# A change to a kernel

A Trainium2 kernel in raw Bass for eight cores. Each change is traced through the code before it is run; then its result is given, and at the end why.

## The inputs

From the reference program:

~~~python
D_MODEL = 1024
BATCH = 8
SEQ = 2048
DEPTH = 1
DEC_BATCH = 128
DEC_SEQ = 8
PAST_LEN = 16384
MIX_WIDTH = D_MODEL
SGU_WIDTH = MIX_WIDTH // 2
SGU_GROUPS = 8
SGU_GROUP_DIM = SGU_WIDTH // SGU_GROUPS
SGU_CHUNK = 128
RET_WIDTH = MIX_WIDTH - SGU_WIDTH
RET_HEADS = 4
RET_DK = RET_WIDTH // RET_HEADS
RET_DV = RET_WIDTH // RET_HEADS
RET_CHUNK = 128
ROPE_THETA = 10000.0
PLE_DIM = 256
RMS_EPS = 1e-6
LN_EPS = 1e-5
IN_WIDTH = 3 * SGU_WIDTH + RET_HEADS * (2 * RET_DK + 2 * RET_DV)
def setup_inputs(seed: int = 0) -> dict:
    key = jax.random.key(seed)
    ks = jax.random.split(key, 16)
    f32 = jnp.float32
    nrm = lambda k, shape, s: jax.random.normal(k, shape, f32) * s
    return {
        "x_prompt": nrm(ks[0], (BATCH, SEQ, D_MODEL), 1.0),
        "x_sample": nrm(ks[1], (DEC_BATCH, DEC_SEQ, D_MODEL), 1.0),
        "state_ret": nrm(ks[2], (DEPTH, DEC_BATCH, RET_HEADS, RET_DK, RET_DV), 0.5),
        "p_prompt": nrm(ks[3], (DEPTH, BATCH, SEQ, PLE_DIM), 1.0),
        "p_sample": nrm(ks[4], (DEPTH, DEC_BATCH, DEC_SEQ, PLE_DIM), 1.0),
        "w_in": nrm(ks[5], (DEPTH, D_MODEL, IN_WIDTH), D_MODEL ** -0.5),
        "w_out": nrm(ks[6], (DEPTH, MIX_WIDTH, D_MODEL), MIX_WIDTH ** -0.5),
        "norm_pre": 1.0 + nrm(ks[7], (DEPTH, D_MODEL), 0.05),
        "norm_post": 1.0 + nrm(ks[8], (DEPTH, D_MODEL), 0.05),
        "sgu_w": nrm(ks[9], (DEPTH, SGU_GROUPS, SGU_CHUNK, SGU_CHUNK), SGU_CHUNK ** -0.5),
        "sgu_b": 1.0 + nrm(ks[10], (DEPTH, SGU_GROUPS, SGU_CHUNK), 0.1),
        "sgu_ln": 1.0 + nrm(ks[11], (DEPTH, SGU_WIDTH), 0.05),
        "ret_gn": 1.0 + nrm(ks[12], (DEPTH, RET_HEADS * RET_DV), 0.05),
        "w_ple_proj": nrm(ks[13], (DEPTH, PLE_DIM, D_MODEL), PLE_DIM ** -0.5),
        "w_ple_gate": nrm(ks[14], (DEPTH, D_MODEL, D_MODEL), D_MODEL ** -0.5),
    }
~~~

## The kernel

This version passes the check below. Parts that the changes do not touch are left out, as marked.

~~~python
import numpy as np
from contextlib import ExitStack
import concourse.bass as bass
import concourse.mybir as mybir
from concourse.bass_utils import run_bass_kernel_spmd
F32 = mybir.dt.float32
BF16 = mybir.dt.bfloat16
ALU = mybir.AluOpType
AF = mybir.ActivationFunctionType
NCORES = 8
D = 1024
SEQ = 2048
NCH = 16
INW = 3584
PLE = 256
PAST = 16384
RMS_EPS = 1e-6
LN_EPS = 1e-5
GAM = [1.0 - 2.0 ** (-5.0 - h) for h in range(4)]
NSLOT = 4
SPOS = 7
NPOS = NCH + 1
TILE = list(range(NCH))
TILE.insert(SPOS, NCH)
SU, SV, SG, ZQ, ZK, ZV, RG = 0, 1, 2, 3, 4, 5, 6
Z_ORDER = ([(p, ZQ) for p in range(4)] + [(p, ZK) for p in range(4)] + [(p, SV) for p in range(4)]
# ... lines 27 to 29 left out
Z_AT = {b: i for i, b in enumerate(Z_ORDER)}
Z_DONE = {SU: "z_su", SV: "z_sv", SG: "z_sg", ZQ: "z_q", ZK: "z_k", ZV: "z_v", RG: "z_rg"}
Z_FREE = {SU: "su", SV: "sv", SG: "sg", ZQ: "rotq", ZK: "rotk", ZV: "vb", RG: "g2"}
W_BLOCKS = [ZQ, ZK, SV, SU, ZV, RG, SG]
CF = {}
# ... lines 35 to 39 left out
CF_W = _off
def _host_consts():
    cf = np.zeros((128, CF_W), np.float32)
    def put(name, arr):
        o, w = CF[name]
        cf[:, o:o + w] = np.asarray(arr, np.float64).reshape(128, w).astype(np.float32)
# ... lines 46 to 64 left out
    def rope(pos):
        ang = pos.astype(np.float64)[:, None] * inv[None, :]
        c, s = np.cos(ang), np.sin(ang)
        return np.concatenate([c, c, -s, s], axis=1).astype(np.float32)
    rope_all = np.concatenate([rope(np.arange(SEQ)).reshape(NCH, 128, 256), rope(PAST + t8)[None]], axis=0)
    return cf, np.ascontiguousarray(rope_all)
NSTG = 7
STG_NAMES = ([("w", nb, c) for nb in W_BLOCKS[:5] for c in range(4)] + ["wsT"]
             + [("w", nb, c) for nb in W_BLOCKS[5:] for c in range(4)])
PLAIN_NAMES = [("wout", k) for k in range(8)] + [("wgate", k) for k in range(8)] + [("wple", k) for k in range(2)] + ["wsTs"]
SLOT_OF = {n: i % NSTG for i, n in enumerate(STG_NAMES)}
SLOT_OF.update({n: (len(STG_NAMES) + 2 + i) % 5 for i, n in enumerate(PLAIN_NAMES)})
SLOT_LIST = [[n for n in STG_NAMES + PLAIN_NAMES if SLOT_OF[n] == i] for i in range(NSTG)]
SLOT_USE = {n: j + 1 for names in SLOT_LIST for j, n in enumerate(names)}
W_AT = {(nb, c): 4 * i + c + 1 for i, nb in enumerate(W_BLOCKS) for c in range(4)}
PLAIN_AT = {n: 29 + (i // 2) for i, n in enumerate(PLAIN_NAMES[:18])}
XT_USE0 = len(SLOT_LIST[4]) - 3
def prompt_tiles(pos):
    return pos + 1 if pos < SPOS else pos
def build_program():
    nc = bass.Bass("TRN2", target_bir_lowering=False, dynamic_dma_scratch_size=1024)
    def din(name, shape):
        return nc.dram_tensor(name, list(shape), F32, kind="ExternalInput").ap()
    def dout(name, shape):
        return nc.dram_tensor(name, list(shape), F32, kind="ExternalOutput").ap()
# ... lines 90 to 92 left out
    st_in = din("st", [16, 4, 128, 128])
# ... lines 94 to 110 left out
    st = ExitStack()
    with st:
        def sb(name, shape, dt=F32):
            return st.enter_context(nc.sbuf_tensor("s_" + name, list(shape), dt))
        def psum(name, shape, dt=F32):
            return st.enter_context(nc.psum_tensor("ps_" + name, list(shape), dt))
# ... lines 117 to 124 left out
        dd = sb("dd", [128, 4, 128])
# ... lines 126 to 133 left out
        mhalf = sb("mhalf", [128, 4])
        X = [sb("x%d" % i, [128, D]) for i in range(NSLOT)]
        A = [sb("xt%d" % i, [128, 8, 128], BF16) for i in range(NSLOT)]
        QK = [sb("qk%d" % i, [128, 8, 128], BF16) for i in range(NSLOT)]
        VX = [sb("vx%d" % i, [128, 512], BF16) for i in range(NSLOT)]
        KRB = [sb("kr%d" % i, [128, 512], BF16) for i in range(NSLOT)]
        SUB = [sb("su%d" % i, [128, 512]) for i in range(NSLOT)]
        PT = [sb("pt%d" % i, [128, 2, 128], BF16) for i in range(NSLOT)]
        RP = [sb("rope%d" % i, [128, 256]) for i in range(NSLOT)]
        QR = [sb("qr%d" % i, [128, 512], BF16) for i in range(NSLOT)]
        VB = [sb("vb%d" % i, [128, 512], BF16) for i in range(2)]
        VH = [sb("vh%d" % i, [128, 512], BF16) for i in range(2)]
        SC = [sb("sc%d" % i, [128, 4, 128], BF16) for i in range(2)]
        TMP = [sb("tmp%d" % i, [128, 512]) for i in range(6)]
        BA = [sb("ba%d" % i, [128, 1024]) for i in range(2)]
# ... lines 149 to 151 left out
        ZZ = psum("z", [128, 1024])
        TT = psum("t", [128, 512])
        GG = psum("g", [128, 2560])
        PTv = TT[:].bitcast(BF16).rearrange("p (k n) -> p k n", k=8)
        def sems(eng, names):
            return {n: st.enter_context(nc.semaphore(eng + "_" + n)) for n in names.split()}
        pe_s = sems("pe", "xt z_su z_sv z_sg z_q z_k z_v z_rg qkt qt7 sc u o sgu mxt out x1t gate ple si so su7 tout tple tx1 tgate")
        act_s = sems("act", "sq xta wa vb sv su sg g2 qk qk7 sbf mx dump x1 th s0a so tsq tx1a tth")
        dve_s = sems("dve", "ident xtd wd rotq rotk st6 mv svn vx sc S gst gmv ot mixa d x1 x1b th y vm km s1 sgb wsT wsTs td tx1 tx1b tg ty")
        pool_s = sems("pool", "mhalf ms rstd rms e2 dd qr kr vh ve rs sgm mixb gve grs ms2 rstd2 pt xt s0p vx7 tms")
        d_stg = [st.enter_context(nc.semaphore("d_stg%d" % i)) for i in range(NSTG)]
        d_x = [st.enter_context(nc.semaphore("d_x%d" % i)) for i in range(NSLOT)]
        d_rp = [st.enter_context(nc.semaphore("d_rp%d" % i)) for i in range(NSLOT)]
        d_y = [st.enter_context(nc.semaphore("d_y%d" % i)) for i in range(NSLOT)]
        d_st = [st.enter_context(nc.semaphore("d_st%d" % i)) for i in range(5)]
        d_ss = [st.enter_context(nc.semaphore("d_ss%d" % i)) for i in range(5)]
        d_c = sems("dma", "ld_ident ld_cf ld_gT ld_gln ld_gn ld_bT ld_gpost ld_p st_v st_sp st_yt0 st_yt1")
        def cfs(name):
            o, w = CF[name]
            return cf[:, o:o + w]
        def h4(ap):
            return ap.rearrange("p (h n) -> p h n", h=4)
        def flat(ap):
            return ap.rearrange("p k n -> p (k n)")
        stg = [stage[:, i * 1024:(i + 1) * 1024] for i in range(4)] + [xst[:], BA[0][:], BA[1][:]]
        stb = stage[:].bitcast(BF16)
        S0f = [stage[:, i * 512:(i + 1) * 512] for i in range(3)] + [SUB[2][:], SUB[3][:]]
        S0b = [stb[:, 3072 + i * 512:3584 + i * 512] for i in range(4)]
        KRS = stb[:, 5120:5632]
        VM = stb[:, 5632:7680].rearrange("p (b h n) -> p b h n", b=4, h=4)
        KM = [QR[2][:], QR[3][:], stb[:, 7680:8192], KRS]
        def sl(pos):
            return pos % NSLOT
        def zb(pos, nb):
            i = Z_AT[pos, nb] % 2
            return ZZ[:, i * 512:(i + 1) * 512]
        def gb(i):
            return GG[:, i * 512:(i + 1) * 512]
        def kr_of(pos):
            return KRS if pos == SPOS else KRB[sl(pos)][:]
        def su_of(pos):
            return SUB[pos if pos < 4 else pos % 2][:]
        def qr_of(pos):
            return QR[pos if pos < 4 else pos % 2][:]
        def tq(pos):
            i = (2 * pos) % 6 if pos < 4 else 0
            return TMP[i], TMP[i + 1]
        def tk(pos):
            i = (2 * pos + 2) % 6 if pos < 4 else 2
            return TMP[i], TMP[i + 1]
        def tsv(pos):
            return TMP[(4, 5, 0, 1)[pos] if pos < 4 else 3 if pos == SPOS else 0]
        def tot(pos):
            return TMP[(2, 4, 0, 2)[pos] if pos < 4 else 5]
        def tg2(pos):
            return TMP[(3, 5, 1, 3)[pos] if pos < 4 else 4]
        def tsg(pos):
            return TMP[(4, 5, 0, 1)[pos] if pos < 4 else 2]
        def bd(pos):
            return BA[pos % 2 if pos < 4 else 0]
        def bth(pos):
            return BA[pos % 2 if pos < 4 else 1]
        def sc_(pos, a, b):
            return stat[sl(pos)][:, a:b]
        def ssq(pos):
            return sc_(pos, 0, 1)
        def ms(pos):
            return sc_(pos, 1, 2)
        def rstd(pos):
            return sc_(pos, 2, 3)
        def rms(pos):
            return sc_(pos, 3, 4)
        def e2(pos):
            return sc_(pos, 4, 8)
        def gve(pos):
            return sc_(pos, 8, 12)
        def grs(pos):
            return sc_(pos, 12, 16)
        def ssq2(pos):
            return sc_(pos, 16, 17)
        def ms2(pos):
            return sc_(pos, 17, 18)
        def rstd2(pos):
            return sc_(pos, 18, 19)
        def mv(pos):
            return sc_(pos, 25, 27)
        def ve(pos):
            return sc_(pos, 27, 28)
        def rs(pos):
            return sc_(pos, 28, 29)
        def x_count(pos):
            return 16 * (pos // NSLOT + 1)
        OB = {0: 4, 1: 0, 2: 1, 3: 4}
        def ob(pos):
            return OB[pos] if pos < 4 else 4
        def og(pos):
            return 2 * (pos % 2) if pos < 4 else 0
        def pg(pos):
            return (0, 2, 0, 2)[pos] if pos < 4 else 2
        def sp_program(e):
# ... lines 252 to 264 left out
            def w_chunk(nb, c):
                i = SLOT_OF["w", nb, c]
                src = w_in.rearrange("(k p) n -> p k n", p=128)[:, 2 * c:2 * c + 2, nb * 512:(nb + 1) * 512]
                free_slot(("w", nb, c))
                e.dma_start(out=stg[i].rearrange("p (k n) -> p k n", k=2), in_=src).then_inc(d_stg[i], 16)
            def plain(name, src, p=128, cols=1024):
                i = SLOT_OF[name]
                free_slot(name)
                e.dma_start(out=stg[i][0:p, 0:cols], in_=src).then_inc(d_stg[i], 16)
            def x_load(pos):
                if pos >= NSLOT:
                    e.wait_ge(d_y[sl(pos)], x_count(pos - NSLOT))
                e.dma_start(out=X[sl(pos)][:], in_=x_d[TILE[pos]]).then_inc(d_x[sl(pos)], 16)
            def rope_load(pos):
                if pos >= NSLOT:
                    e.wait_ge(dve_s["rotk"], pos - NSLOT + 1)
                e.dma_start(out=RP[sl(pos)][:], in_=rope_d[TILE[pos]]).then_inc(d_rp[sl(pos)], 16)
            def xT_load(pos):
                if pos == 4:
                    e.wait_ge(dve_s["wsTs"], 1)
                else:
                    e.wait_ge(pool_s["xt"], pos - 4)
                e.dma_start(out=xst[:], in_=xT_d[TILE[pos]]).then_inc(d_stg[4], 16)
            def p_load(pos):
                if pos > 0:
                    e.wait_ge(pool_s["pt"], pos)
                e.dma_start(out=pst[:], in_=pT_d[TILE[pos]]).then_inc(d_c["ld_p"], 16)
            def y_store(pos):
                e.wait_ge(dve_s["y"], pos + 1)
                dst = ys if pos == SPOS else yp[TILE[pos] * 128:(TILE[pos] + 1) * 128, :]
                e.dma_start(out=dst, in_=X[sl(pos)][:]).then_inc(d_y[sl(pos)], 16)
            def state_load(f):
                i = f % 5
                if f == 0:
                    e.wait_ge(wd, 37)
                    e.wait_ge(wa, 37)
                if f == 3:
                    e.wait_ge(dve_s["mixa"], 4)
                if 5 <= f < 21:
                    b = f - 5
                    e.wait_ge(act_s["s0a"] if b % 2 == 0 else pool_s["s0p"], b // 2 + 1)
                if f >= 21:
                    e.wait_ge(d_ss[i], 16 * len([b for b in range(f - 20) if (16 + b) % 5 == i]))
                if f < 16:
                    src = st_in[f].rearrange("h d e -> d h e")
                else:
                    gi, h = (f - 16) // 4, f % 4
                    src = st_in[4 * gi:4 * gi + 4, h].rearrange("b d e -> d b e")
                e.dma_start(out=h4(S0f[i]), in_=src).then_inc(d_st[i], 16)
            def state_store(b):
                i = (16 + b) % 5
                e.wait_ge(dve_s["s1"], b + 1)
                gi, h = b // 4, b % 4
                e.dma_start(out=ss_out[4 * gi:4 * gi + 4, h].rearrange("b d e -> d b e"), in_=h4(S0f[i])).then_inc(d_ss[i], 16)
            e.dma_start(out=cf[:, 0:128], in_=cf_d[:, 0:128]).then_inc(d_c["ld_ident"], 16)
            x_load(0)
# ... lines 321 to 374 left out
            for pos in range(5, NPOS):
# ... lines 376 to 384 left out
                    rope_load(pos + 3)
                if pos + 1 < NPOS:
                    p_load(pos + 1)
                if pos == SPOS - 1:
                    for f in range(5):
                        state_load(f)
                if pos == SPOS:
                    for f in range(5, 9):
                        state_load(f)
                if pos > SPOS:
                    for b in range(3 * (pos - SPOS - 1), min(16, 3 * (pos - SPOS - 1) + 1)):
                        state_store(b)
                if pos > 5:
                    y_store(u - 1)
                if pos == SPOS:
                    for f in range(9, 20):
                        state_load(f)
                if pos > SPOS:
                    b0 = 3 * (pos - SPOS - 1)
# ... lines 404 to 423 left out
        def pe_program(e):
# ... lines 425 to 469 left out
            def q7tr():
                e.wait_ge(act_s["x1"], SPOS - 1)
                e.wait_ge(pool_s["qr"], SPOS + 1)
                for h in range(4):
                    m = e.transpose(out=PTv[:, h, :], in_=qr_of(SPOS)[:, h * 128:(h + 1) * 128], identity=identb[:])
                m.then_inc(pe_s["qt7"], 1)
            def k7tr():
                e.wait_ge(pool_s["kr"], SPOS + 1)
                for h in range(4):
                    m = e.transpose(out=PTv[:, 4 + h, :], in_=KRS[:, h * 128:(h + 1) * 128], identity=identb[:])
                m.then_inc(pe_s["qkt"], 1)
            def scores(pos):
                e.wait_ge(act_s["qk"], pos + 1)
                g = h4(gb(2))
                for h in range(4):
                    m = e.matmul(out=g[:, h, :], lhsT=QK[sl(pos)][:, 4 + h, :], rhs=QK[sl(pos)][:, h, :], start=True, stop=True)
                m.then_inc(pe_s["sc"], 1)
            def uu(pos):
                e.wait_ge(pool_s["vh"], pos + 1)
                g = h4(gb(3))
                kr = KRB[sl(pos)]
                for h in range(4):
                    m = e.matmul(out=g[:, h, :], lhsT=kr[:, h * 128:(h + 1) * 128], rhs=VH[pos % 2][:, h * 128:(h + 1) * 128], start=True, stop=True)
                m.then_inc(pe_s["u"], 1)
            def oo(pos):
                t = TILE[pos]
                e.wait_ge(dve_s["sc"], pos + 1)
                if t > 0:
                    e.wait_ge(act_s["sbf"], t)
                o4 = h4(gb(ob(pos)))
                for h in range(4):
                    m = e.matmul(out=o4[:, h, :], lhsT=SC[pos % 2][:, h, :], rhs=VB[pos % 2][:, h * 128:(h + 1) * 128], start=True, stop=(t == 0))
                    if t > 0:
                        m = e.matmul(out=o4[:, h, :], lhsT=QK[sl(pos)][:, h, :], rhs=Sbf[t % 2][:, h, :], start=False, stop=True)
                m.then_inc(pe_s["o"], 1)
# ... lines 505 to 515 left out
            def mixtr(pos):
                e.wait_ge(dve_s["mixa"], pos + 1)
                e.wait_ge(pool_s["mixb"], pos + 1)
                for h in range(4):
                    e.transpose(out=PTv[:, h, :], in_=VX[sl(pos)][:, h * 128:(h + 1) * 128], identity=identb[:])
                for h in range(4):
                    m = e.transpose(out=PTv[:, 4 + h, :], in_=KRB[sl(pos)][:, h * 128:(h + 1) * 128], identity=identb[:])
                m.then_inc(pe_s["mxt"], 1)
            def out_half(pos, n):
                if n == 0:
                    e.wait_ge(act_s["mx"], pos + 1)
                for k in range(8):
                    if pos == 0 and n == 0:
                        e.wait_ge(wd if k % 2 == 0 else wa, PLAIN_AT["wout", k])
                    m = e.matmul(out=gb(og(pos) + n), lhsT=A[sl(pos)][:, k, :], rhs=wout[:, k, n * 512:(n + 1) * 512], start=(k == 0), stop=(k == 7))
                m.then_inc(pe_s["out"], 1)
            def x1tr(pos):
                e.wait_ge(dve_s["x1b"], pos + 1)
                for k in range(8):
                    m = e.transpose(out=PTv[:, k, :], in_=QK[sl(pos)][:, k, :], identity=identb[:])
                m.then_inc(pe_s["x1t"], 1)
            def gate(pos):
                e.wait_ge(act_s["x1"], pos + 1)
                for n in range(2):
                    for k in range(8):
                        if pos == 0 and n == 0:
                            e.wait_ge(wd if k % 2 == 0 else wa, PLAIN_AT["wgate", k])
                        m = e.matmul(out=gb(og(pos) + n), lhsT=A[sl(pos)][:, k, :], rhs=wgate[:, k, n * 512:(n + 1) * 512], start=(k == 0), stop=(k == 7))
                m.then_inc(pe_s["gate"], 1)
            def ple(pos):
                e.wait_ge(pool_s["pt"], pos + 1)
                for n in range(2):
                    for k in range(2):
                        if pos == 0 and n == 0:
                            e.wait_ge(wd if k == 0 else wa, 37)
                        m = e.matmul(out=gb(pg(pos) + n), lhsT=PT[sl(pos)][:, k, :], rhs=wple[:, k, n * 512:(n + 1) * 512], start=(k == 0), stop=(k == 1))
                m.then_inc(pe_s["ple"], 1)
            def s_inter(b):
                if b == 0:
                    e.wait_ge(dve_s["ot"], SPOS)
                    e.wait_ge(act_s["qk7"], 1)
                e.wait_ge(act_s["s0a"] if b % 2 == 0 else pool_s["s0p"], b // 2 + 1)
                o4 = h4(gb(4))
                for h in range(4):
                    r = e.matmul(out=o4[:, h, 8 * b:8 * b + 8], lhsT=S0b[b % 4][:, h * 128:(h + 1) * 128], rhs=QK[sl(SPOS)][:, h, 8 * b:8 * b + 8],
                                 start=(b == 0 and h == 0), stop=False)
                r.then_inc(pe_s["si"], 1)
            def s_out():
                e.wait_ge(dve_s["sc"], SPOS + 1)
                o4 = h4(gb(4))
                for h in range(4):
                    m = e.matmul(out=o4[:, h, :], lhsT=VB[SPOS % 2][:, h * 128:(h + 1) * 128], rhs=SC[SPOS % 2][:, h, :], start=False, stop=(h == 3))
                m.then_inc(pe_s["so"], 1)
            def s_otr():
                o4 = h4(gb(4))
                e.wait_ge(act_s["so"], 1)
                for h in range(4):
                    m = e.transpose(out=o4[:, h, :], in_=tot(SPOS)[:, h * 128:(h + 1) * 128], identity=cfs("ident"))
                m.then_inc(pe_s["o"], 1)
            def s_upd(b):
                gi, h = b // 4, b % 4
                if b == 0:
                    e.wait_ge(dve_s["vm"], 1)
                if b % 4 == 0:
                    e.wait_ge(dve_s["km"], b // 4 + 1)
                if b > 0:
                    e.wait_ge(dve_s["s1"], b)
                e.matmul(out=h4(gb(4)), lhsT=KM[gi][:, h * 128:(h + 1) * 128], rhs=VM[:, :, h, :], start=True, stop=True).then_inc(pe_s["su7"], 1)
            xtr(0)
            z(0, ZQ)
# ... lines 586 to 706 left out
            def fill(pos, n, m=0):
                if pos == SPOS:
                    for _ in range(min(n, len(inter))):
                        s_inter(inter.pop(0))
                elif pos > SPOS and m and upd:
                    if upd[0] % 3 == 0:
                        e.wait_ge(dve_s["ot"], pos)
                    s_upd(upd.pop(0))
# ... lines 715 to 817 left out
        def act_program(e):
            wa = act_s["wa"]
            def w_cast(nb, c):
                i, k = SLOT_OF["w", nb, c], 2 * c + 1
                if nb == ZQ and c == 0:
                    e.wait_ge(d_c["ld_gT"], 16)
                e.wait_ge(d_stg[i], 16 * SLOT_USE["w", nb, c])
                e.activation(out=win[:, k, nb * 512:(nb + 1) * 512], in_=stg[i][:, 512:1024], func=AF.Identity, scale=gT[:, k:k + 1]).then_inc(wa, 1)
            def plain(name, dst, scale):
                i = SLOT_OF[name]
                e.wait_ge(d_stg[i], 16 * SLOT_USE[name])
                if name[0] == "wout" and name[1] >= 4:
                    if name[1] == 5:
                        e.wait_ge(d_c["ld_gn"], 16)
                    e.activation(out=dst, in_=stg[i], func=AF.Identity, scale=gn[:, name[1] - 4:name[1] - 3]).then_inc(wa, 1)
                else:
                    e.activation(out=dst, in_=stg[i], func=AF.Copy, scale=scale).then_inc(wa, 1)
            def sq(pos):
                e.wait_ge(d_x[sl(pos)], x_count(pos))
                e.activation(out=flat(QK[sl(pos)][:]), in_=X[sl(pos)][:], func=AF.Square, accum_out=ssq(pos)).then_inc(act_s["sq"], 1)
            def xta(pos):
                g0 = 2 * (pos % 2)
                gx = GG[:, g0 * 512:(g0 + 2) * 512].rearrange("p (k n) -> p k n", k=8)
                e.wait_ge(pe_s["xt"], 2 * pos + 2)
                e.activation(out=A[sl(pos)][:, 4:8, :], in_=gx[:, 4:8, :], func=AF.Copy).then_inc(act_s["xta"], 1)
            def vb(pos):
                e.wait_ge(pool_s["rms"], pos + 1)
                e.wait_ge(pe_s["z_v"], pos + 1)
                e.activation(out=VB[pos % 2][:], in_=zb(pos, ZV), func=AF.Identity, scale=rms(pos)).then_inc(act_s["vb"], 1)
            def sv(pos):
                if pos == 0:
                    e.wait_ge(pool_s["rstd"], 4)
                if pos < 4:
                    e.wait_ge(pool_s["kr"], 2 if pos < 2 else 3)
                else:
                    e.wait_ge(pool_s["kr"] if pos == SPOS else pool_s["qr"], pos + 1)
                e.wait_ge(pe_s["z_sv"], pos + 1)
                e.activation(out=tsv(pos)[:], in_=zb(pos, SV), func=AF.Gelu_apprx_tanh, scale=rstd(pos)).then_inc(act_s["sv"], 1)
            def su(pos):
                e.wait_ge(pe_s["z_su"], pos + 1)
                e.activation(out=su_of(pos), in_=zb(pos, SU), func=AF.Gelu_apprx_tanh, scale=rstd(pos)).then_inc(act_s["su"], 1)
            def sg(pos):
                if pos < 4:
                    e.wait_ge(pool_s["mixb"], (2, 2, 3, 3)[pos])
                else:
                    e.wait_ge(pool_s["kr"], pos + 1)
                e.wait_ge(pe_s["z_sg"], pos + 1)
                e.activation(out=tsg(pos)[:], in_=zb(pos, SG), func=AF.Silu, scale=rstd(pos)).then_inc(act_s["sg"], 1)
            def g2(pos):
                if pos == 3:
                    e.wait_ge(pool_s["mixb"], 1)
                if pos == 4:
                    e.wait_ge(pool_s["sgm"], 4)
                if pos > 4:
                    e.wait_ge(pool_s["mixb"], pos)
                e.wait_ge(pe_s["z_rg"], pos + 1)
                e.activation(out=tg2(pos)[:], in_=zb(pos, RG), func=AF.Silu, scale=rstd(pos)).then_inc(act_s["g2"], 1)
            def qk(pos):
                e.wait_ge(pe_s["qkt"], pos + 1)
                if pos == SPOS:
                    e.activation(out=QK[sl(pos)][:, 4:8, :], in_=PTv[:, 4:8, :], func=AF.Copy).then_inc(act_s["qk"], 1)
                else:
                    e.activation(out=QK[sl(pos)][:], in_=PTv, func=AF.Copy).then_inc(act_s["qk"], 1)
            def q7():
                e.wait_ge(pe_s["qt7"], 1)
                e.activation(out=QK[sl(SPOS)][:, 0:4, :], in_=PTv[:, 0:4, :], func=AF.Copy).then_inc(act_s["qk7"], 1)
            def sbf(pos):
                t = TILE[pos]
                e.wait_ge(dve_s["S"], prompt_tiles(pos))
                e.activation(out=Sbf[(t + 1) % 2][:], in_=Sst[:], func=AF.Copy).then_inc(act_s["sbf"], 1)
            def mx(pos):
                e.wait_ge(pe_s["mxt"], pos + 1)
                e.activation(out=A[sl(pos)][:], in_=PTv, func=AF.Copy).then_inc(act_s["mx"], 1)
            def dump(pos):
                e.wait_ge(pe_s["out"], 2 * pos + 2)
                e.activation(out=flat(A[sl(pos)][:]), in_=GG[:, og(pos) * 512:(og(pos) + 2) * 512], func=AF.Square, accum_out=ssq2(pos)).then_inc(act_s["dump"], 1)
            def x1(pos):
                e.wait_ge(pe_s["x1t"], pos + 1)
                e.activation(out=A[sl(pos)][:], in_=PTv, func=AF.Copy).then_inc(act_s["x1"], 1)
            def th(pos):
                if pos < 4:
                    e.wait_ge(dve_s["x1"], pos + 3) if pos < 2 else e.wait_ge(dve_s["y"], pos - 1)
                else:
                    e.wait_ge(dve_s["y"], pos)
                e.wait_ge(pe_s["gate"], pos + 1)
                e.activation(out=bth(pos)[:], in_=GG[:, og(pos) * 512:(og(pos) + 2) * 512], func=AF.Tanh, scale=0.5).then_inc(act_s["th"], 1)
            def s0(b):
                f = b
                e.wait_ge(d_st[f % 5], 16 * (f // 5 + 1))
                if b >= 4:
                    e.wait_ge(pe_s["si"], b - 3)
                e.activation(out=S0b[b % 4], in_=S0f[f % 5], func=AF.Copy).then_inc(act_s["s0a"], 1)
            def so():
                e.wait_ge(pe_s["so"], 1)
                e.wait_ge(pool_s["mixb"], SPOS)
                e.activation(out=tot(SPOS)[:], in_=gb(4), func=AF.Copy).then_inc(act_s["so"], 1)
            sq(0)
            xta(0)
# ... lines 916 to 999 left out
            sg(4)
            sq(5)
            sbf(4)
            inter = list(range(0, 16, 2))
            for pos in range(5, NPOS):
                u = pos - 1
                if pos > 5:
                    th(u - 1)
                if pos == SPOS:
                    q7()
                    s0(inter.pop(0))
                mx(u)
                if pos == SPOS:
                    s0(inter.pop(0))
                vb(pos)
                if pos == SPOS:
                    s0(inter.pop(0))
                    s0(inter.pop(0))
                qk(pos)
                dump(u)
                if pos == SPOS:
                    s0(inter.pop(0))
                    s0(inter.pop(0))
                sv(pos)
                if pos == SPOS:
                    s0(inter.pop(0))
                su(pos)
                if pos == SPOS:
                    s0(inter.pop(0))
                g2(pos)
                if pos == SPOS:
                    so()
# ... lines 1032 to 1041 left out
            for n in range(2):
                e.wait_ge(pe_s["tout"], n + 1)
                e.activation(out=flat(QK[s][:, 4 * n:4 * n + 4, :]), in_=ZZ[:, n * 512:(n + 1) * 512], func=AF.Square,
                             accum_out=ssq2(last) if n == 0 else sc_(last, 62, 63)).then_inc(act_s["tsq"], 1)
            for n in range(2):
                e.wait_ge(pe_s["tx1"], n + 1)
                e.activation(out=A[s][:, 4 * n:4 * n + 4, :], in_=PTv[:, 4 * n:4 * n + 4, :], func=AF.Copy).then_inc(act_s["tx1a"], 1)
            e.wait_ge(dve_s["y"], last)
            for m in range(2):
                e.wait_ge(pe_s["tgate"], 2 + m + 1)
                e.activation(out=BA[1][:, m * 512:(m + 1) * 512], in_=gb(2 + m), func=AF.Tanh, scale=0.5).then_inc(act_s["tth"], 1)
        def dve_program(e):
            wd = dve_s["wd"]
            def w_cast(nb, c):
                i, k = SLOT_OF["w", nb, c], 2 * c
                if nb == ZQ and c == 0:
                    e.wait_ge(d_c["ld_gT"], 16)
                e.wait_ge(d_stg[i], 16 * SLOT_USE["w", nb, c])
                e.tensor_scalar(out=win[:, k, nb * 512:(nb + 1) * 512], in0=stg[i][:, 0:512], scalar1=gT[:, k:k + 1], scalar2=None, op0=ALU.mult).then_inc(wd, 1)
# ... lines 1061 to 1071 left out
            def xtd(pos):
                g0 = 2 * (pos % 2)
                gx = GG[:, g0 * 512:(g0 + 2) * 512].rearrange("p (k n) -> p k n", k=8)
                e.wait_ge(pe_s["xt"], 2 * pos + 1)
                e.tensor_copy(out=A[sl(pos)][:, 0:4, :], in_=gx[:, 0:4, :]).then_inc(dve_s["xtd"], 1)
# ... lines 1077 to 1105 left out
            def st6(pos):
                e.wait_ge(act_s["sv"], pos + 1)
                e.bn_stats(out=sc_(pos, 19, 25), in_=tsv(pos)[:]).then_inc(dve_s["st6"], 1)
            def mv_(pos):
                e.wait_ge(dve_s["st6"], pos + 1)
                e.bn_aggr(out=mv(pos), in_=sc_(pos, 19, 25)).then_inc(dve_s["mv"], 1)
            def svn(pos):
                t = tsv(pos)[:]
                e.wait_ge(pool_s["rs"], pos + 1)
                e.tensor_scalar(out=t, in0=t, scalar1=mv(pos)[:, 0:1], scalar2=rs(pos), op0=ALU.subtract, op1=ALU.mult).then_inc(dve_s["svn"], 1)
            def vx(pos):
                t = tsv(pos)[:]
                if pos == 0:
                    e.wait_ge(d_c["ld_gln"], 16)
                if pos == SPOS:
                    e.wait_ge(dve_s["svn"], pos + 1)
                    e.tensor_tensor(out=t, in0=t, in1=gln[:], op=ALU.mult).then_inc(dve_s["svn"], 1)
                else:
                    e.wait_ge(dve_s["svn"], pos + 1 if pos < SPOS else pos + 2)
                    e.tensor_tensor(out=VX[sl(pos)][:], in0=t, in1=gln[:], op=ALU.mult).then_inc(dve_s["vx"], 1)
# ... lines 1126 to 1151 left out
            def gst(pos, h):
                if h == 0:
                    e.wait_ge(pe_s["o"], pos + 1)
                m = e.bn_stats(out=sc_(pos, 29 + 6 * h, 35 + 6 * h), in_=h4(gb(ob(pos)))[:, h, :])
                if h == 3:
                    m.then_inc(dve_s["gst"], 1)
            def gmv(pos):
                e.wait_ge(dve_s["gst"], pos + 1)
                for h in range(4):
                    m = e.bn_aggr(out=sc_(pos, 53 + 2 * h, 55 + 2 * h), in_=sc_(pos, 29 + 6 * h, 35 + 6 * h))
                m.then_inc(dve_s["gmv"], 1)
# ... lines 1163 to 1175 left out
            def sgb(pos):
                if pos == 0:
                    e.wait_ge(d_c["ld_bT"], 16)
                c = 8 if pos == SPOS else 0
                e.wait_ge(pe_s["sgu"], pos + 1)
                g8 = gb(2).rearrange("p (g n) -> p g n", g=8)
                e.tensor_tensor(out=g8, in0=g8, in1=bT[:, c:c + 8].unsqueeze(2).to_broadcast([128, 8, 64]), op=ALU.add).then_inc(dve_s["sgb"], 1)
            def mixa(pos):
                e.wait_ge(pool_s["sgm"], pos + 1)
                e.wait_ge(dve_s["sgb"], pos + 1)
                e.tensor_tensor(out=VX[sl(pos)][:], in0=su_of(pos), in1=gb(2), op=ALU.mult).then_inc(dve_s["mixa"], 1)
            def dmul(pos):
                g = GG[:, og(pos) * 512:(og(pos) + 2) * 512]
                if pos == 0:
                    e.wait_ge(d_c["ld_gpost"], 16)
                    e.wait_ge(act_s["wa"], 28)
                if 2 <= pos < 4:
                    e.wait_ge(dve_s["x1"], pos - 1)
                if pos >= 4:
                    e.wait_ge(dve_s["y"], 3) if pos == 4 else e.wait_ge(dve_s["x1"], pos)
                e.wait_ge(pool_s["rstd2"], pos + 1)
                e.scalar_tensor_tensor(out=bd(pos)[:], in0=g, scalar=rstd2(pos), in1=gpost[:], op0=ALU.mult, op1=ALU.mult).then_inc(dve_s["d"], 1)
            def x1(pos):
                e.wait_ge(dve_s["d"], pos + 1)
                e.tensor_tensor(out=X[sl(pos)][:], in0=X[sl(pos)][:], in1=bd(pos)[:], op=ALU.add).then_inc(dve_s["x1"], 1)
            def x1b(pos):
                e.wait_ge(dve_s["x1"], pos + 1)
                e.tensor_copy(out=flat(QK[sl(pos)][:]), in_=X[sl(pos)][:]).then_inc(dve_s["x1b"], 1)
            def thm(pos):
                e.wait_ge(act_s["th"], pos + 1)
                e.wait_ge(pe_s["ple"], pos + 1)
                e.scalar_tensor_tensor(out=bth(pos)[:], in0=bth(pos)[:], scalar=1.0, in1=GG[:, pg(pos) * 512:(pg(pos) + 2) * 512], op0=ALU.add, op1=ALU.mult).then_inc(dve_s["th"], 1)
            def yadd(pos):
                e.wait_ge(dve_s["th"], pos + 1)
                e.tensor_tensor(out=X[sl(pos)][:], in0=X[sl(pos)][:], in1=bth(pos)[:], op=ALU.add).then_inc(dve_s["y"], 1)
            def s1(b):
                i = (16 + b) % 5
                e.wait_ge(d_st[i], 16 * ((16 + b) // 5 + 1))
                e.wait_ge(pe_s["su7"], b + 1)
                e.scalar_tensor_tensor(out=S0f[i], in0=S0f[i], scalar=float(GAM[b % 4] ** 8), in1=gb(4), op0=ALU.mult, op1=ALU.add).then_inc(dve_s["s1"], 1)
            def km(gi):
                e.tensor_scalar(out=KM[gi], in0=KRS, scalar1=cfs("gm4")[:, gi:gi + 1], scalar2=None, op0=ALU.mult).then_inc(dve_s["km"], 1)
            e.wait_ge(d_c["ld_ident"], 16)
            e.tensor_copy(out=identb[:], in_=cfs("ident")).then_inc(dve_s["ident"], 1)
# ... lines 1220 to 1349 left out
            for pos in range(5, NPOS):
# ... lines 1351 to 1360 left out
                if pos > 5:
                    yadd(u - 1)
                if pos == SPOS:
                    e.wait_ge(wd, 37)
                    e.wait_ge(act_s["wa"], 37)
                    e.wait_ge(pool_s["vh"], SPOS + 1)
                    for bb in range(4):
                        m = e.tensor_scalar(out=VM[:, bb], in0=h4(VH[SPOS % 2][:]), scalar1=cfs("bm4")[:, bb:bb + 1], scalar2=None, op0=ALU.mult)
                    m.then_inc(dve_s["vm"], 1)
                    e.wait_ge(pool_s["kr"], SPOS + 1)
                    for gi in range(3):
                        km(gi)
# ... lines 1373 to 1417 left out
        def pool_program(e):
            def chain(pos):
                e.wait_ge(act_s["sq"], pos + 1)
                e.tensor_scalar(out=ms(pos), in0=ssq(pos), scalar1=1.0 / D, scalar2=RMS_EPS, op0=ALU.mult, op1=ALU.add).then_inc(pool_s["ms"], 1)
                e.wait_ge(pool_s["ms"], pos + 1)
                e.tensor_tensor(out=rstd(pos), in0=ms(pos), in1=mhalf[:, 0:1], op=ALU.pow).then_inc(pool_s["rstd"], 1)
                if pos >= 4:
                    gn_eps(pos)
                e.wait_ge(pool_s["rstd"], pos + 1)
                e.tensor_tensor(out=rms(pos), in0=rstd(pos), in1=rstd(pos), op=ALU.mult).then_inc(pool_s["rms"], 1)
            def gn_eps(pos):
                if pos == 0:
                    e.wait_ge(d_c["ld_cf"], 16)
                e.tensor_scalar(out=e2(pos), in0=cfs("gepss" if pos == SPOS else "geps"), scalar1=ms(pos), scalar2=None, op0=ALU.mult).then_inc(pool_s["e2"], 1)
            def xt(pos):
                e.wait_ge(d_stg[4], 16 * (XT_USE0 + pos))
                e.wait_ge(pe_s["gate"], pos - 3)
                e.tensor_copy(out=flat(A[sl(pos)][:]), in_=xst[:]).then_inc(pool_s["xt"], 1)
            def pt(pos):
                e.wait_ge(d_c["ld_p"], 16 * (pos + 1))
                if pos >= 4:
                    e.wait_ge(pe_s["ple"], pos - 3)
                e.tensor_copy(out=flat(PT[sl(pos)][:]), in_=pst[:]).then_inc(pool_s["pt"], 1)
            def qr(pos):
                ra, rb = tq(pos)
                e.wait_ge(dve_s["rotq"], pos + 1)
                e.tensor_tensor(out=qr_of(pos), in0=ra[:], in1=rb[:], op=ALU.add).then_inc(pool_s["qr"], 1)
            def kr(pos):
                ra, rb = tk(pos)
                if pos == SPOS:
                    e.wait_ge(dve_s["wd"], 37)
                    e.wait_ge(act_s["wa"], 37)
                e.wait_ge(dve_s["rotk"], pos + 1)
                e.tensor_tensor(out=kr_of(pos), in0=ra[:], in1=rb[:], op=ALU.add).then_inc(pool_s["kr"], 1)
            def vh(pos):
                wk = cfs("wkvs" if pos == SPOS else "wkv")
                e.wait_ge(act_s["vb"], pos + 1)
                e.tensor_tensor(out=h4(VH[pos % 2][:]), in0=h4(VB[pos % 2][:]), in1=wk.unsqueeze(2).to_broadcast([128, 4, 128]), op=ALU.mult).then_inc(pool_s["vh"], 1)
            def lnr(pos):
                e.wait_ge(dve_s["mv"], pos + 1)
                e.tensor_scalar(out=ve(pos), in0=mv(pos)[:, 1:2], scalar1=LN_EPS, scalar2=None, op0=ALU.add).then_inc(pool_s["ve"], 1)
                e.wait_ge(pool_s["ve"], pos + 1)
                e.tensor_tensor(out=rs(pos), in0=ve(pos), in1=mhalf[:, 0:1], op=ALU.pow).then_inc(pool_s["rs"], 1)
            def sgm(pos):
                e.wait_ge(act_s["sg"], pos + 1)
                e.tensor_tensor(out=su_of(pos), in0=su_of(pos), in1=tsg(pos)[:], op=ALU.mult).then_inc(pool_s["sgm"], 1)
            def mixb(pos):
                e.wait_ge(act_s["g2"], pos + 1)
                e.wait_ge(dve_s["ot"], pos + 1)
                e.tensor_tensor(out=KRB[sl(pos)][:], in0=tot(pos)[:], in1=tg2(pos)[:], op=ALU.mult).then_inc(pool_s["mixb"], 1)
            def gnr(pos):
                gm = sc_(pos, 53, 61).rearrange("p (h a) -> p h a", h=4)
                e.wait_ge(pool_s["e2"], pos + 1)
                e.wait_ge(dve_s["gmv"], pos + 1)
                e.tensor_tensor(out=gve(pos), in0=gm[:, :, 1], in1=e2(pos), op=ALU.add).then_inc(pool_s["gve"], 1)
                e.wait_ge(pool_s["gve"], pos + 1)
                e.tensor_tensor(out=grs(pos), in0=gve(pos), in1=mhalf[:], op=ALU.pow).then_inc(pool_s["grs"], 1)
            def r2(pos):
                e.wait_ge(act_s["dump"], pos + 1)
                e.tensor_scalar(out=ms2(pos), in0=ssq2(pos), scalar1=1.0 / D, scalar2=RMS_EPS, op0=ALU.mult, op1=ALU.add).then_inc(pool_s["ms2"], 1)
                e.wait_ge(pool_s["ms2"], pos + 1)
                e.tensor_tensor(out=rstd2(pos), in0=ms2(pos), in1=mhalf[:, 0:1], op=ALU.pow).then_inc(pool_s["rstd2"], 1)
            def s0(b):
                e.wait_ge(d_st[b % 5], 16 * (b // 5 + 1))
                if b >= 4:
                    e.wait_ge(pe_s["si"], b - 3)
                e.tensor_copy(out=S0b[b % 4], in_=S0f[b % 5]).then_inc(pool_s["s0p"], 1)
            e.memset(mhalf[:], -0.5).then_inc(pool_s["mhalf"], 1)
            e.wait_ge(pool_s["mhalf"], 1)
            chain(0)
            chain(1)
# ... lines 1489 to 1492 left out
            for h in range(4):
                m = e.tensor_scalar(out=dd[:, h, :], in0=cfs("tm"), scalar1=cfs("dcol")[:, h:h + 1], scalar2=None, op0=ALU.mult)
            m.then_inc(pool_s["dd"], 1)
            qr(1)
            qr(2)
# ... lines 1498 to 1541 left out
            chain(5)
            gnr(4)
            pt(5)
            for pos in range(5, NPOS):
                u = pos - 1
                mixb(u)
                qr(pos)
                if pos == SPOS:
                    s0(1)
                kr(pos)
                if pos == SPOS:
                    s0(3)
                vh(pos)
                if pos == SPOS:
                    s0(5)
                    s0(7)
                if pos + 2 < NPOS:
                    xt(pos + 2)
                if pos + 1 < NPOS:
                    pt(pos + 1)
                r2(u)
                if pos == SPOS:
                    s0(9)
                    s0(11)
                    s0(13)
                lnr(pos)
                if pos != SPOS:
                    gnr(pos)
                if pos == SPOS:
                    s0(15)
                    e.wait_ge(dve_s["svn"], SPOS + 2)
                    e.tensor_copy(out=VX[sl(SPOS)][:], in_=tsv(SPOS)[:]).then_inc(pool_s["vx7"], 1)
                sgm(pos)
                if pos == SPOS:
                    gnr(pos)
                if pos + 1 < NPOS:
                    chain(pos + 1)
            last = NCH
            mixb(last)
            e.wait_ge(act_s["tsq"], 1)
            e.tensor_scalar(out=sc_(last, 61, 62), in0=ssq2(last), scalar1=1.0 / D, scalar2=RMS_EPS, op0=ALU.mult, op1=ALU.add).then_inc(pool_s["tms"], 1)
            e.wait_ge(act_s["tsq"], 2)
            e.wait_ge(pool_s["tms"], 1)
            e.tensor_scalar(out=ms2(last), in0=sc_(last, 62, 63), scalar1=1.0 / D, scalar2=sc_(last, 61, 62), op0=ALU.mult, op1=ALU.add).then_inc(pool_s["ms2"], 1)
            e.wait_ge(pool_s["ms2"], last + 1)
            e.tensor_tensor(out=rstd2(last), in0=ms2(last), in1=mhalf[:, 0:1], op=ALU.pow).then_inc(pool_s["rstd2"], 1)
        with nc.Block() as block:
            block.sync(sp_program)
# ... lines 1590 to 1594 left out
_PROG = {}
def _get_program():
    if "nc" not in _PROG:
        _PROG["nc"] = build_program()
    return _PROG["nc"]
def _prep(x_prompt, x_sample, state_ret, p_prompt, p_sample, w_in, w_out, norm_pre, norm_post,
# ... lines 1601 to 1615 left out
    bT = np.ascontiguousarray(np.concatenate([sgu_b.T, np.tile(sgu_b[:, :8], (1, 16)).T], axis=1))
# ... lines 1617 to 1643 left out
~~~

## The check

Each version is built for the chip and then run in the instruction-level simulator with its race detector on. The run must end, and the outputs must be finite and agree with the reference within bounds. A version can fail by a data race, a semaphore race, a deadlock, NaN or inf, wrong values, a read of memory that it has not written, or a refusal by the build. The simulator fills memory that was never written with NaN and refuses most reads of bytes that still belong to an earlier tile.

## Change 1, to the kernel above

~~~diff
--- before.py
+++ after.py
@@ -82,7 +82,7 @@
 def prompt_tiles(pos):
     return pos + 1 if pos < SPOS else pos
 def build_program():
-    nc = bass.Bass("TRN2", target_bir_lowering=False, dynamic_dma_scratch_size=1024)
+    nc = bass.Bass("TRN2", target_bir_lowering=False, dynamic_dma_scratch_size=4096)
     def din(name, shape):
         return nc.dram_tensor(name, list(shape), F32, kind="ExternalInput").ap()
     def dout(name, shape):
@@ -156,14 +156,15 @@
         def sems(eng, names):
             return {n: st.enter_context(nc.semaphore(eng + "_" + n)) for n in names.split()}
         pe_s = sems("pe", "xt z_su z_sv z_sg z_q z_k z_v z_rg qkt qt7 sc u o sgu mxt out x1t gate ple si so su7 tout tple tx1 tgate")
-        act_s = sems("act", "sq xta wa vb sv su sg g2 qk qk7 sbf mx dump x1 th s0a so tsq tx1a tth")
+        act_s = sems("act", "sq xta wa vb sv su sg g2 qk qk7 sbf mx dump x1 th so tsq tx1a tth")
         dve_s = sems("dve", "ident xtd wd rotq rotk st6 mv svn vx sc S gst gmv ot mixa d x1 x1b th y vm km s1 sgb wsT wsTs td tx1 tx1b tg ty")
-        pool_s = sems("pool", "mhalf ms rstd rms e2 dd qr kr vh ve rs sgm mixb gve grs ms2 rstd2 pt xt s0p vx7 tms")
+        pool_s = sems("pool", "mhalf ms rstd rms e2 dd qr kr vh ve rs sgm mixb gve grs ms2 rstd2 pt xt vx7 tms")
         d_stg = [st.enter_context(nc.semaphore("d_stg%d" % i)) for i in range(NSTG)]
         d_x = [st.enter_context(nc.semaphore("d_x%d" % i)) for i in range(NSLOT)]
         d_rp = [st.enter_context(nc.semaphore("d_rp%d" % i)) for i in range(NSLOT)]
         d_y = [st.enter_context(nc.semaphore("d_y%d" % i)) for i in range(NSLOT)]
         d_st = [st.enter_context(nc.semaphore("d_st%d" % i)) for i in range(5)]
+        d_sb = [st.enter_context(nc.semaphore("d_sb%d" % i)) for i in range(4)]
         d_ss = [st.enter_context(nc.semaphore("d_ss%d" % i)) for i in range(5)]
         d_c = sems("dma", "ld_ident ld_cf ld_gT ld_gln ld_gn ld_bT ld_gpost ld_p st_v st_sp st_yt0 st_yt1")
         def cfs(name):
@@ -176,7 +177,9 @@
         stg = [stage[:, i * 1024:(i + 1) * 1024] for i in range(4)] + [xst[:], BA[0][:], BA[1][:]]
         stb = stage[:].bitcast(BF16)
         S0f = [stage[:, i * 512:(i + 1) * 512] for i in range(3)] + [SUB[2][:], SUB[3][:]]
-        S0b = [stb[:, 3072 + i * 512:3584 + i * 512] for i in range(4)]
+        S0B_AT = [11, 12, 13, 14, 15, 2, 3, 4, 5, None, 0, 1, 6, 7, 8, 9]
+        S0b = [SUB[2][:].bitcast(BF16)[:, 0:512] if j is None else stb[:, j * 512:(j + 1) * 512] for j in S0B_AT]
+        S0F_SI = {16: 7, 17: 9, 18: 10, 20: 12}
         KRS = stb[:, 5120:5632]
         VM = stb[:, 5632:7680].rearrange("p (b h n) -> p b h n", b=4, h=4)
         KM = [QR[2][:], QR[3][:], stb[:, 7680:8192], KRS]
@@ -295,21 +298,14 @@
                 e.dma_start(out=dst, in_=X[sl(pos)][:]).then_inc(d_y[sl(pos)], 16)
             def state_load(f):
                 i = f % 5
-                if f == 0:
-                    e.wait_ge(wd, 37)
-                    e.wait_ge(wa, 37)
-                if f == 3:
+                if f in S0F_SI:
+                    e.wait_ge(pe_s["si"], S0F_SI[f])
+                if f == 19:
                     e.wait_ge(dve_s["mixa"], 4)
-                if 5 <= f < 21:
-                    b = f - 5
-                    e.wait_ge(act_s["s0a"] if b % 2 == 0 else pool_s["s0p"], b // 2 + 1)
                 if f >= 21:
                     e.wait_ge(d_ss[i], 16 * len([b for b in range(f - 20) if (16 + b) % 5 == i]))
-                if f < 16:
-                    src = st_in[f].rearrange("h d e -> d h e")
-                else:
-                    gi, h = (f - 16) // 4, f % 4
-                    src = st_in[4 * gi:4 * gi + 4, h].rearrange("b d e -> d b e")
+                gi, h = (f - 16) // 4, f % 4
+                src = st_in[4 * gi:4 * gi + 4, h].rearrange("b d e -> d b e")
                 e.dma_start(out=h4(S0f[i]), in_=src).then_inc(d_st[i], 16)
             def state_store(b):
                 i = (16 + b) % 5
@@ -385,19 +381,13 @@
                     rope_load(pos + 3)
                 if pos + 1 < NPOS:
                     p_load(pos + 1)
-                if pos == SPOS - 1:
-                    for f in range(5):
-                        state_load(f)
-                if pos == SPOS:
-                    for f in range(5, 9):
-                        state_load(f)
                 if pos > SPOS:
                     for b in range(3 * (pos - SPOS - 1), min(16, 3 * (pos - SPOS - 1) + 1)):
                         state_store(b)
                 if pos > 5:
                     y_store(u - 1)
                 if pos == SPOS:
-                    for f in range(9, 20):
+                    for f in range(16, 20):
                         state_load(f)
                 if pos > SPOS:
                     b0 = 3 * (pos - SPOS - 1)
@@ -554,10 +544,10 @@
                 if b == 0:
                     e.wait_ge(dve_s["ot"], SPOS)
                     e.wait_ge(act_s["qk7"], 1)
-                e.wait_ge(act_s["s0a"] if b % 2 == 0 else pool_s["s0p"], b // 2 + 1)
+                e.wait_ge(d_sb[b // 4], 64)
                 o4 = h4(gb(4))
                 for h in range(4):
-                    r = e.matmul(out=o4[:, h, 8 * b:8 * b + 8], lhsT=S0b[b % 4][:, h * 128:(h + 1) * 128], rhs=QK[sl(SPOS)][:, h, 8 * b:8 * b + 8],
+                    r = e.matmul(out=o4[:, h, 8 * b:8 * b + 8], lhsT=S0b[b][:, h * 128:(h + 1) * 128], rhs=QK[sl(SPOS)][:, h, 8 * b:8 * b + 8],
                                  start=(b == 0 and h == 0), stop=False)
                 r.then_inc(pe_s["si"], 1)
             def s_out():
@@ -901,12 +891,6 @@
                     e.wait_ge(dve_s["y"], pos)
                 e.wait_ge(pe_s["gate"], pos + 1)
                 e.activation(out=bth(pos)[:], in_=GG[:, og(pos) * 512:(og(pos) + 2) * 512], func=AF.Tanh, scale=0.5).then_inc(act_s["th"], 1)
-            def s0(b):
-                f = b
-                e.wait_ge(d_st[f % 5], 16 * (f // 5 + 1))
-                if b >= 4:
-                    e.wait_ge(pe_s["si"], b - 3)
-                e.activation(out=S0b[b % 4], in_=S0f[f % 5], func=AF.Copy).then_inc(act_s["s0a"], 1)
             def so():
                 e.wait_ge(pe_s["so"], 1)
                 e.wait_ge(pool_s["mixb"], SPOS)
@@ -1000,32 +984,18 @@
             sg(4)
             sq(5)
             sbf(4)
-            inter = list(range(0, 16, 2))
             for pos in range(5, NPOS):
                 u = pos - 1
                 if pos > 5:
                     th(u - 1)
                 if pos == SPOS:
                     q7()
-                    s0(inter.pop(0))
                 mx(u)
-                if pos == SPOS:
-                    s0(inter.pop(0))
                 vb(pos)
-                if pos == SPOS:
-                    s0(inter.pop(0))
-                    s0(inter.pop(0))
                 qk(pos)
                 dump(u)
-                if pos == SPOS:
-                    s0(inter.pop(0))
-                    s0(inter.pop(0))
                 sv(pos)
-                if pos == SPOS:
-                    s0(inter.pop(0))
                 su(pos)
-                if pos == SPOS:
-                    s0(inter.pop(0))
                 g2(pos)
                 if pos == SPOS:
                     so()
@@ -1210,7 +1180,7 @@
                 e.tensor_tensor(out=X[sl(pos)][:], in0=X[sl(pos)][:], in1=bth(pos)[:], op=ALU.add).then_inc(dve_s["y"], 1)
             def s1(b):
                 i = (16 + b) % 5
-                e.wait_ge(d_st[i], 16 * ((16 + b) // 5 + 1))
+                e.wait_ge(d_st[i], 16 * ((16 + b) // 5 - (2 if i else 3)))
                 e.wait_ge(pe_s["su7"], b + 1)
                 e.scalar_tensor_tensor(out=S0f[i], in0=S0f[i], scalar=float(GAM[b % 4] ** 8), in1=gb(4), op0=ALU.mult, op1=ALU.add).then_inc(dve_s["s1"], 1)
             def km(gi):
@@ -1361,8 +1331,7 @@
                 if pos > 5:
                     yadd(u - 1)
                 if pos == SPOS:
-                    e.wait_ge(wd, 37)
-                    e.wait_ge(act_s["wa"], 37)
+                    e.wait_ge(pe_s["si"], 5)
                     e.wait_ge(pool_s["vh"], SPOS + 1)
                     for bb in range(4):
                         m = e.tensor_scalar(out=VM[:, bb], in0=h4(VH[SPOS % 2][:]), scalar1=cfs("bm4")[:, bb:bb + 1], scalar2=None, op0=ALU.mult)
@@ -1478,10 +1447,12 @@
                 e.wait_ge(pool_s["ms2"], pos + 1)
                 e.tensor_tensor(out=rstd2(pos), in0=ms2(pos), in1=mhalf[:, 0:1], op=ALU.pow).then_inc(pool_s["rstd2"], 1)
             def s0(b):
-                e.wait_ge(d_st[b % 5], 16 * (b // 5 + 1))
-                if b >= 4:
-                    e.wait_ge(pe_s["si"], b - 3)
-                e.tensor_copy(out=S0b[b % 4], in_=S0f[b % 5]).then_inc(pool_s["s0p"], 1)
+                if b == 0:
+                    e.wait_ge(dve_s["wd"], 37)
+                    e.wait_ge(act_s["wa"], 37)
+                if b == 9:
+                    e.wait_ge(dve_s["mixa"], 3)
+                e.dma_start(out=h4(S0b[b]), in_=st_in[b].rearrange("h d e -> d h e")).then_inc(d_sb[b // 4], 16)
             e.memset(mhalf[:], -0.5).then_inc(pool_s["mhalf"], 1)
             e.wait_ge(pool_s["mhalf"], 1)
             chain(0)
@@ -1542,36 +1513,34 @@
             chain(5)
             gnr(4)
             pt(5)
+            states = list(range(16))
+            def s0s(pos, n):
+                if pos in (SPOS - 2, SPOS - 1):
+                    for _ in range(n):
+                        s0(states.pop(0))
             for pos in range(5, NPOS):
                 u = pos - 1
                 mixb(u)
                 qr(pos)
-                if pos == SPOS:
-                    s0(1)
                 kr(pos)
-                if pos == SPOS:
-                    s0(3)
+                s0s(pos, 1)
                 vh(pos)
-                if pos == SPOS:
-                    s0(5)
-                    s0(7)
+                s0s(pos, 2)
                 if pos + 2 < NPOS:
                     xt(pos + 2)
                 if pos + 1 < NPOS:
                     pt(pos + 1)
                 r2(u)
-                if pos == SPOS:
-                    s0(9)
-                    s0(11)
-                    s0(13)
+                s0s(pos, 2)
                 lnr(pos)
                 if pos != SPOS:
                     gnr(pos)
                 if pos == SPOS:
-                    s0(15)
                     e.wait_ge(dve_s["svn"], SPOS + 2)
                     e.tensor_copy(out=VX[sl(SPOS)][:], in_=tsv(SPOS)[:]).then_inc(pool_s["vx7"], 1)
+                s0s(pos, 2)
                 sgm(pos)
+                s0s(pos, 1)
                 if pos == SPOS:
                     gnr(pos)
                 if pos + 1 < NPOS:
~~~

### Trace

1. Hunks in order.
 - The DMA scratch goes from 1024 to 4096.
 - Semaphores `s0a` and `s0p` go; `d_sb[0..3]` arrive.
 - `S0b` grows from four buffers to sixteen, placed by `S0B_AT`; `S0F_SI` is new.
 - `state_load` loses f < 16, and its waits change. The SP loop drops loads 0..15 and keeps 16..19.
 - `s_inter` waits on `d_sb[b // 4]` for 64 and reads `S0b[b]`.
 - ACT loses `s0` and its eight calls.
 - `s1` has a new `d_st` count. DVE before VM waits `si` 5 in place of wd/wa 37.
 - Pool `s0` becomes a casting DMA, spread over pos 5 and 6.

2. Map of `stage` in units of 512 bf16. It holds four 1024-wide fp32 staging pieces, so it is 8192 bf16, or 16 units.
 - S0f[0], S0f[1] and S0f[2] are units 0-1, 2-3 and 4-5. KRS is 5120/512 = unit 10. VM is units 11-14. KM[2] is unit 15.
 - S0b: b=0..3 take 11..14, b=4 takes 15, b=5,6 take 2,3, b=7,8 take 4,5, b=9 takes the first half of SUB[2], b=10,11 take 0,1, and b=12..15 take 6..9.
 - No unit repeats and 10 is free of them, so `kr(7)` writing KRS overlaps no state.

3. Do the state DMAs land on live weight staging? `stg[0..3]` cover all of `stage`. At b=0 Pool waits `dve_s["wd"]` 37 and `act_s["wa"]` 37. W blocks give 28 casts per engine and the 18 plain ones give 9 each, so 37 is all of them. wsT has index 20, 20 % 7 = 6, which is BA[1]; wsTs has (31+18) % 5 = 4, which is xst. Neither lies in `stage`. Later DMAs are issued behind that wait on the same queue, so all sixteen are covered.

4. Is SUB[2] free for b=9? `su_of(2)` is SUB[2], and positions from 4 on use SUB[0] or SUB[1]. Its last reader is `mixa(2)`, the third mixa; `if b == 9: e.wait_ge(dve_s["mixa"], 3)` names it. The bitcast gives 1024 bf16, of which 512 are used.

5. Pool placement: calls per position are 1+2+2+2+1 = 8, so pos 5 issues 0..7 and pos 6 issues 8..15. `states` empties exactly. At pos 5 the wait for 37 depends on casts that `ple(0)` itself needs, and `xt(7)` in the same iteration already wants gate 4. No cycle arises from it.

6. The DMA is fp32 DRAM to bf16 SBUF. The Trainium skill's DMA page ties casting to the GpSimd queue, which is where it is issued. The destination is 128 partitions by 4 by 128 inside one row, partition first, matching `d h e`. Legal.

7. `s_inter` and the shared semaphores: four DMAs increment `d_sb[g]` by 16, total 64, and the wait asks for 64. The skill warns that an intermediate value of a shared semaphore says nothing about which bytes landed; only the full total is waited for, so every contributor has landed. b=0: d_sb[0]; b=7: d_sb[1]; b=15: d_sb[3]. The reads find written bytes.

8. Reloads over states, with `si` counted in order.
 - f=16 (i=1, units 2,3) destroys b=5,6: wait 7. f=17 (units 4,5) destroys 7,8: wait 9. f=18 (SUB[2]) destroys 9: wait 10. f=20 (units 0,1) destroys 10,11: wait 12. Each equals last reader plus one.
 - f=19 writes SUB[3]; its last user is `mixa(3)`, and the wait is mixa 4.
 - f=18 no longer waits on mixa directly, but si 10 implies d_sb[2] full, hence DMA 9, issued after mixa 3. Ordered.
 - The loading of f=20 sits in left-out lines, as it did before.

9. `s1` counts: b=0: i=1, 16//5-2 = 1, so 16. b=3: f=19, i=4, 3-2 = 1. b=4: f=20, i=0, 4-3 = 1. b=5: f=21, i=1, 4-2 = 2. b=15: f=31, i=1, 6-2 = 4, and f=16, 21, 26, 31 make four loads. f=21 is held by `d_ss`, after the earlier `s1`, so increments of different loads cannot mix.

10. VM and km overwrite units 11-15, which are states 0..4; `e.wait_ge(pe_s["si"], 5)` covers exactly five. The dropped wd/wa waits follow through si, d_sb[0] and Pool's wait at b=0. KM[0] and KM[1] are QR[2] and QR[3], untouched here.

11. Can DVE's new wait close a cycle? `s_inter(0)` needs `ot` 7 and `qk7`.
 - In the passing code DVE already waited there for `vh` 8. Pool reaches `vh(7)` only after `mixb(6)`, which needs `ot(6)`; so ot(6) precedes VM on DVE. `vb(7)` follows `q7` on ACT, so qk7 is also reached without anything after VM.
 - PE must then issue five `s_inter` before anything needing later DVE work, chiefly `x1tr(6)`, which needs dmul(6) and so `r2(6)`. In the old code Pool's `s0(7)` wanted si 4 before `r2(6)`, so at least four fills precede x1tr. The fifth lies in PE's left-out fill calls. Old `sv(7)` stood behind `s0(10)`, needing si 7, which makes an early fifth likely but does not prove it.

12. SP blocking: 16..19 wait at most si 10 after `y_store(5)`. The old loop's f=19 waited for s0a 8, i.e. s0(14), itself behind si 11. The new SP wait is weaker.

13. Removed ACT and Pool copies: do other waits lean on them? S0b reuse by four is gone, so the si waits in `s0` protected nothing that remains. The gb(4) bank is still guarded by `ot` at b=0. Removing ACT entries only lets ACT reach `sv` sooner, and each of those functions keeps its own waits.

14. Space: growth is 3072 bytes per partition for scratch. Several tensors are declared in left-out lines, so a total cannot be formed. How many descriptors a 4096 scratch must hold at once is not settled by the printed lines either: each DMA has 512 runs, 32 per engine over 16 engines plus one, so one fits easily.

15. Weighing: aliases, counts and semaphores all agree. The remaining risk is the fifth fill before `x1tr(6)` and the unseen space total, neither shown to fail. The riskiest new access is VM over states 0..3, closed by `e.wait_ge(pe_s["si"], 5)`. The forecast is a pass.

Verdict before the run: it passes the check (chance of passing: 77 in 100).

### Result

The version passed the check. It also gave the right result on a Trainium2 chip.

## Why change 1 passed

A near version deadlocked:

~~~text
DeadlockException: Deadlock detected!
simulate(): machine quiescent with 5 timeline(s) still parked — deadlock:
  Core 0: PE is stuck at I-1679 (EventSemaphore, just before kernel.py:550): d_sb0 (Sem221) is 32 and must be >= 64. Everything found on this core that adds to it has run; PL I-5583 (DMACopy, kernel.py:1455) is the last in program order.
  Core 0: PL is stuck at I-5584 (EventSemaphore, just before kernel.py:1424): act_vb (Sem129) is 7 and must be >= 8. ACT I-3860 (Activation, kernel.py:836) would add 1, but comes 4 instructions after I-3856, where ACT is stuck; 9 more instructions would add to it.
[cut]
~~~

From that version to this one:

~~~diff
--- before.py
+++ after.py
@@ -1523,13 +1523,8 @@
                 mixb(u)
                 qr(pos)
-                if pos == SPOS:
-                    s0(1)
                 kr(pos)
-                if pos == SPOS:
-                    s0(3)
+                s0s(pos, 1)
                 vh(pos)
-                if pos == SPOS:
-                    s0(5)
-                    s0(7)
+                s0s(pos, 2)
                 if pos + 2 < NPOS:
                     xt(pos + 2)
@@ -1537,16 +1532,14 @@
                     pt(pos + 1)
                 r2(u)
-                if pos == SPOS:
-                    s0(9)
-                    s0(11)
-                    s0(13)
+                s0s(pos, 2)
                 lnr(pos)
                 if pos != SPOS:
                     gnr(pos)
                 if pos == SPOS:
-                    s0(15)
                     e.wait_ge(dve_s["svn"], SPOS + 2)
                     e.tensor_copy(out=VX[sl(SPOS)][:], in_=tsv(SPOS)[:]).then_inc(pool_s["vx7"], 1)
+                s0s(pos, 2)
                 sgm(pos)
+                s0s(pos, 1)
                 if pos == SPOS:
                     gnr(pos)
~~~

The delicate point is the supply of `d_sb`. `e.wait_ge(d_sb[b // 4], 64)` needs all four casting DMAs of a group, each adding 16. What keeps it right is `states = list(range(16))` with `s0s` called for 1+2+2+2+1 = 8 states at position 5 and 8 at position 6. All sixteen are therefore issued before Pool reaches `vh(7)`, which waits for `vb`.

The near version kept the old odd-only calls at `SPOS`: `s0(1)`, `s0(3)`, then `vh(pos)`. ACT's `s0` calls for the even states are gone, so states 0 and 2 were loaded by nobody. The message fits: `d_sb0` is 32 and must be 64, everything that adds to it has run, and I-5583 (likely `s0(3)`) is the last. Pool then stood at I-5584 for `act_vb` 8, whose activation I-3860 follows I-3856, where ACT was stuck, likely at `mx(6)` waiting for PE.

The odd calls also never reach the 37 waits in `if b == 0:`, but that opens no race on the staging pieces: Pool's `pt(5)` has already waited for `ple` 2, and PE's `ple(0)` waits for both counts of 37. The deciding rule, from code and message: a wait for 64 needs four increments of 16, issued before any Pool wait that depends on it.

The overwrites are held by `S0F_SI` and `e.wait_ge(pe_s["si"], 5)`.

The trace in hindsight. Step 5 decided it: eight issues at each of positions 5 and 6 empty `states`. Step 7 matched this to 64 per semaphore. It did not spell out that all four DMAs of `d_sb[0]` precede Pool's wait in `vh(7)`. The near run shows a plainer fault: two of the four are never issued at all.



The recounts agree: 28 + 9 = 37 casts, unit positions, `si` thresholds 7, 9, 10, 12, `s1` counts 1, 1, 1, 2, 4.

Step 11's fifth fill rested on left-out PE lines, and step 14's space on left-out tensors. The pass settles both for this build; the chip run also gave the right result.

To carry over. When copies split between two engines become DMAs issued from one, check that every index is still issued, and that all the DMAs of each completion total are issued before the issuing engine meets a wait that depends on its consumer.
